# A change to a kernel

A Trainium2 kernel in raw Bass. Each change is traced through the code before it is run; then its result is given, and at the end why.

## The inputs

From the reference program:

~~~python
D_MODEL = 2048
BATCH = 1
SEQ = 256
DEPTH = 2
PLE_DIM = 256
POOL_EXPAND = 2
E_POOL = POOL_EXPAND * D_MODEL
POOL_WINDOWS = (2, 4, 8, 16)
N_POOL_GROUPS = len(POOL_WINDOWS)
G_POOL = E_POOL // N_POOL_GROUPS
N_HEADS = D_MODEL // 128
Q_RANK = 512
KV_RANK = 512
NOPE_DIM = 128
ROPE_DIM = 64
V_DIM = 128
QK_DIM = NOPE_DIM + ROPE_DIM
E_MLA = N_HEADS * V_DIM
ROPE_THETA = 10000.0
Q_BLOCK = 128
SM_SCALE = QK_DIM ** -0.5
NEG_INF = -1e30
EPS = 1e-6
N_POOL_LAYERS = (DEPTH + 1) // 2
N_MLA_LAYERS = DEPTH // 2
MLA_IN_DIM = Q_RANK + KV_RANK + ROPE_DIM + E_MLA
DEPTH_2 = 1
MEM_LEN = 256
HEAD_DIM = 64
A_WIDTH = 3 * D_MODEL // 8
A_HEADS = A_WIDTH // HEAD_DIM
A_PATTERNS = ((128, 1), (512, 4), (2048, 16))
B_WIDTH = D_MODEL // 4
B_HEADS = B_WIDTH // HEAD_DIM
BLOCK_Q = 128
C_HEADS = 4
C_VW = 3 * D_MODEL // 8
C_DV = C_VW // C_HEADS
C_DK = C_DV // 2
C_KW = C_HEADS * C_DK
C_GATE_RANK = 16
C_GATE_TAU = 16.0
C_CHUNK = 64
MIX_WIDTH = A_WIDTH + B_WIDTH + C_VW
def setup_inputs(seed=0):
    out = dict(first_inputs(seed))
    for name, value in second_inputs(seed + 1).items():
        if name != "x":
            out[name + "_2"] = value
    return out
def setup_inputs(seed=0):
    import zlib
    import numpy as np
    out = dict(_drawn_inputs(seed))
    spreads = {}
    factors = {'pool_scale': 2.949,
     'mla_q_norm': 4.87,
     'mla_kv_norm': 3.716,
     'ple_norm': 8.0,
     'mem_norm_2': 8.0,
     'f_bias_2': 64.0,
     'c_gate_b_2': 7.554,
     'c_norm_2': 5.779,
     'norm_cross_2': 8.0,
     'conv_b_2': 38.233,
     'norm_ffn_2': 8.0}
    for name, (base, spread) in spreads.items():
        noise = np.random.default_rng([zlib.crc32(name.encode()), seed]).standard_normal(out[name].shape)
        drawn = base * np.exp(spread * noise) if base else spread * noise
        out[name] = __import__('jax').numpy.asarray(drawn.astype(out[name].dtype))
    for name, factor in factors.items():
        out[name] = (out[name] * factor).astype(out[name].dtype)
    return out
~~~

## The kernel

This version passes the check below. Parts that the changes do not touch are left out, as marked.

~~~python
import math
from collections import defaultdict, namedtuple
from contextlib import ExitStack, contextmanager
import numpy as np
import concourse.bass as bass
from concourse import mybir
F32, F32R, I32 = mybir.dt.float32, mybir.dt.float32r, mybir.dt.int32
ACT = mybir.ActivationFunctionType
ALU = mybir.AluOpType
AXX = mybir.AxisListType.X
D = 2048
T = 256
KT = D // 128
NCH = D // 512
# ... lines 15 to 18 left out
Q_RANK = KV_RANK = 512
NOPE, ROPE, VD = 128, 64, 128
A_W, B_W, C_KW, C_VW = 768, 512, 384, 768
A_H, B_H, C_H, C_DK, C_DV = 12, 8, 4, 96, 192
Z_W = 3 * A_W + 3 * B_W + B_H + 2 * C_KW + 2 * C_VW + 16
# ... lines 24 to 35 left out
MIN_W = (Q_RANK + KV_RANK + ROPE + D) // 7
ZW = 480
Z_FIRST = [(8 * ZW, ZW), (12 * ZW, Z_W - 12 * ZW)] + [(c * ZW, ZW) for c in range(4)]
# ... lines 39 to 41 left out
LINEARS = [("pool", 160, 24), ("pool_out", 64, 4), ("proj0", 4, 4), ("gate0", 32, 4), ("mla_in", 24, 3), ("uq", 12, 6),
# ... lines 43 to 45 left out
CHUNKS_END = {n: sum(c for _, _, c in LINEARS[:k + 1]) for k, (n, _, _) in enumerate(LINEARS)}
# ... lines 47 to 57 left out
GAIN_TILES = {"pre0": 16, "pre1": 16, "ple0": 16, "ple1": 16, "pool_scale": 32, "q_norm": 4, "kv_norm": 4, "mix": 16,
              "cross": 16, "ffn": 16, "mem": 16, "conv_b": 43, "conv_w0": 43, "conv_w1": 43, "conv_w2": 43}
GAIN = {name: sum(list(GAIN_TILES.values())[:k]) for k, name in enumerate(GAIN_TILES)}
GAIN_COLS = sum(GAIN_TILES.values())
def laid_out(inputs):
    def features(a):
        return np.ascontiguousarray(a.T.reshape(-1, 128, a.shape[0]).transpose(1, 0, 2))
    columns = []
    for _, name, row in GAINS:
# ... lines 67 to 113 left out
    def add(self, name, k=1):
        self.n[name] = self.n.get(name, 0) + k
# ... lines 116 to 125 left out
def units_of(nkt, width=512):
# ... lines 127 to 130 left out
def build(nc, a, out):
# ... lines 132 to 134 left out
    def S(name):
        if name not in sems:
            sems[name] = ctx.enter_context(nc.semaphore(name))
        return sems[name]
# ... lines 139 to 157 left out
    sums = fixed("square_sums", [128, 16, 2, 4])
# ... lines 159 to 167 left out
    xh, xl = xhl[:, :, 0, :], xhl[:, :, 1, :]
# ... lines 169 to 218 left out
    LG_ = [arena(f"logits{j}", 7680 * j + 5632, [128, 512]) for j in range(4)]
# ... lines 220 to 223 left out
    KVM = 115456 - 512
    memt = arena("mem_tokens", 32768, [128, 2, D])
    memf = arena("mem_features", 49152, [128, KT, T])
    kvm = arena("mem_kv", KVM, [128, 2, 1024])
# ... lines 228 to 231 left out
    mix = arena("mixed", MIX0, [128, 2, D])
# ... lines 233 to 263 left out
    cqt = arena("cross_q", 32768, [128, 2, 512])
# ... lines 265 to 267 left out
    fgr = arena("ffn_gate", 113664, [128, 4, T])
# ... lines 269 to 275 left out
    ps = ctx.enter_context(nc.psum_tensor("ps", [128, 8, 512], F32))[:]
# ... lines 277 to 297 left out
    def tokens(ap):
        return ap.rearrange("(t p) n -> p t n", p=128)
# ... lines 300 to 304 left out
    def products(eng, linear, more=0):
        eng.wait_ge(S("w_used"), UNITS_END[linear] + RING + more)
    def evacuated(eng, linear):
        for back in (2, 1):
            c = CHUNKS_END[linear] - back
            eng.wait_ge(S(f"mm_free{c % 2}"), c // 2 + 2)
    def gate_columns_out(eng):
        for n in (CHUNKS_END["ckv"], CHUNKS_END["ckv"] + 1):
            eng.wait_ge(S(f"mm_free{n % 2}"), n // 2 + 2)
    def set_read(eng, n):
        eng.wait_ge(S(f"mm_free{n % 2}"), n // 2 + 2)
# ... lines 316 to 321 left out
    def chunk_out(eng, linear, c, of=4):
        n = CHUNKS_END[linear] - of + c
        eng.wait_ge(S(f"mm_free{n % 2}"), n // 2 + 2)
# ... lines 325 to 327 left out
    def gated(eng, n, chunks=4):
        eng.wait_ge(S("gated"), 2 + 4 * n + chunks)
# ... lines 330 to 336 left out
        before = None
# ... lines 338 to 353 left out
    def _(sp):
        t = Tally()
        def unit(src, kts, width):
# ... lines 357 to 362 left out
            sp.dma_start(dst, src).then_inc(S(f"raw_full{slot}"), 16)
            t.add("unit")
        def chunk(w, nkt, col, width=512):
            for kts in units_of(nkt, width):
                unit(w[:, kts[0]:kts[-1] + 1, bass.ds(col, width)], kts, width)
        def load(dst, src, sem):
            sp.dma_start(dst, src).then_inc(S(sem), 16)
# ... lines 370 to 398 left out
        def layer_end(n):
            for c in range(NCH):
                chunk(w_proj[n], 2, c * 512)
            columns(w_gate[n])
# ... lines 403 to 416 left out
        for col, width in Z_FIRST:
# ... lines 418 to 421 left out
        for col, width in Z_LAST:
            chunk(w_in2, KT, col, width)
        chunk(w_out2, KT, 0)
        def forget_rows(dst, heads, ones_row, sums, sem):
            n = heads.stop - heads.start
            load(dst[ones_row:ones_row + 1].rearrange("o h t -> o (h t)"), a["c_ones"][:, 0:n * T], sem)
            load(dst[1 - ones_row:2 - ones_row].rearrange("o h t -> o (h t)"), sums[heads, :], sem)
# ... lines 429 to 453 left out
    def _(pe):
# ... lines 455 to 462 left out
        def to_bank(src, f0, tiles=2):
            b = take_bank()
            for k in range(tiles):
                for tt in range(2):
                    f = f0 + k * 128
                    last = pe.transpose(TB(b)[:, k * 256 + tt * 128:k * 256 + tt * 128 + 128], src[:, tt, f:f + 128], ident)
            last.then_inc(S("t_full"), 1)
        def xpose(src, nkt, ready=None):
# ... lines 471 to 474 left out
        def last_banks(n):
            total = t.n["bank"]
            def ready(k):
                if k % 2 == 0:
                    g = total - n + k // 2
                    pe.wait_ge(S(f"t_free{g % 4}"), g // 4 + 2)
            return ready
        def chunk(xhi, xlo, nkt, width=512, ready=None):
            for _ in chunk_units(xhi, xlo, nkt, width, ready):
                pass
        def chunk_units(xhi, xlo, nkt, width=512, ready=None):
            s = t.n.get("chunk", 0) % 2
            pe.wait_ge(S(f"mm_free{s}"), t.at(f"set{s}", 1))
# ... lines 488 to 508 left out
        def feature_chunk(xs, nkt, banks, width=512, ready=None):
            s = t.n.get("chunk", 0) % 2
            pe.wait_ge(S(f"mm_free{s}"), t.at(f"set{s}", 1))
# ... lines 512 to 529 left out
        def feature_pairs(xhi, xlo, nkt, width=512, ready=None):
            s = t.n.get("chunk", 0) % 2
            pe.wait_ge(S(f"mm_free{s}"), t.at(f"set{s}", 1))
            for kts in units_of(nkt, width):
                slot = t.n.get("unit", 0) % RING
                pe.wait_ge(S("w_lo"), t.at("unit", RAW + 1))
                for n, k in enumerate(kts):
                    if ready:
                        ready(k)
                    for j in range(width // 128):
                        cols = slice(n * width + j * 128, n * width + j * 128 + 128)
# ... lines 541 to 544 left out
                        last = pe.matmul(dst, wl, xhi[:, k, :], start=False, stop=k == nkt - 1, skip_group_check=True)
                last.then_inc(S("w_used"), 1)
                t.add("unit")
# ... lines 548 to 574 stand in the diff
                    chunk(xhi, xlo, nkt, width, ready if c == 0 else None)
        def split_ready(name, before=0):
            return lambda k: pe.wait_ge(S(name), before + k // 2 + 1) if k % 2 == 0 else None
        ready = split_ready("x_split")
# ... lines 579 to 591 left out
        def pool_group(pooled, first=False):
            feature_chunk(xhl, KT, 0, ready=ready if first else None)
            feature_chunk(xhl, KT, 1, ready=square_sums if first else None)
            if first:
# ... lines 596 to 598 left out
            feature_chunk(phl, 8, 0, ready=pooled)
            feature_chunk(phl, 8, 1)
        pool_group(pooled_ready(1), True)
        with pe.Fori(0, WB - 1) as g, t.loop(g, WB - 1, unit=UNITS_POOL, chunk=6, set0=3, set1=3):
            pool_group(pooled_ready(g * 2 + 3))
# ... lines 604 to 618 stand in the diff
            if k == 8:
                chunk_out(pe, "mla_in", 1, of=3)
                xpose(lat[:, :, 0:512], 4)
                q_banks.append(last_banks(2))
        chunk(xh, xl, KT, MIN_W, q_latents)
        chunk(qlh, qll, 4, ready=q_banks[0])
        chunk_out(pe, "mla_in", 2, of=3)
        xpose(lat[:, :, 512:1024], 4)
        ready_kv = last_banks(2)
        for _ in range(2):
# ... lines 629 to 631 left out
        for tt in range(2):
            last = pe.transpose(TB(b)[0:64, tt * 128:tt * 128 + 128], kpe[:, tt, :], ident)
        last.then_inc(S("t_full"), 1)
        for _ in range(3):
            chunk(qlh, qll, 4)
        def head_chunk_units(chunks):
            for kind, c in chunks:
                if kind == "gate":
                    yield from chunk_units(xh, xl, KT, MIN_W)
                else:
                    yield from chunk_units(klh, kll, 4, ready=ready_kv if c == 0 else None)
        for n in range(BEFORE_HEADS):
            for _ in head_chunk_units(HEAD_CHUNKS[n:n + 1]):
# ... lines 645 to 707 left out
        def attention(parts, chunks):
# ... lines 709 to 734 left out
            def step(j, head):
# ... lines 736 to 741 left out
                if head(0):
                    s, (at, hd) = slot(j, 0), head(0)
                    B = TB(s)
                    if at is CROSS:
                        q_st, k_st = cqt[:, :, hd * 128:hd * 128 + 128], kvm[:, :, hd * 128:hd * 128 + 128]
# ... lines 747 to 759 left out
            banks_read(pe, t)
            over_heads(pe, t, parts, step, behind=3)
# ... lines 762 to 775 stand in the diff
                pe.wait_ge(S("rel_in"), 16 * A_H)
            b = take_bank()
            pe.matmul(TB(b), flip, relb[:, 2 * n:2 * n + 2, :].rearrange("p h n -> p (h n)"), start=True, stop=True).then_inc(S("t_full"), 1)
        chunk(xh, xl, KT, ZW)
        gate_columns_out(pe)
        b = take_bank()
        for tt in range(2):
            last = pe.transpose(TB(b)[0:16, tt * 128:tt * 128 + 128], z[:, tt, Z_GL:Z_GL + 16], ident)
        last.then_inc(S("t_full"), 1)
        chunk(xh, xl, KT, ZW)
        banks_read(pe, t)
        for tt in range(2):
            b = take_bank()
            pe.matmul(TB(b)[:, 0:C_KW], glt[:, tt * 128:tt * 128 + 128], w2a, start=True, stop=True).then_inc(S("t_full"), 1)
        chunk(xh, xl, KT, ZW)
# ... lines 791 to 794 left out
        chunk(xh, xl, KT, ZW)
        columns(turns=2, width=ZW)
        for _, width in Z_LAST:
            chunk(xh, xl, KT, width)
# ... lines 799 to 818 left out
        for tt in range(2):
            b = take_bank()
            tok = slice(tt * 128, tt * 128 + 128)
# ... lines 822 to 824 left out
        for lv in range(8):
# ... lines 826 to 828 left out
            for tt in range(2 if lv else 1):
                b = take_bank()
                ktok = slice(tt * 128, tt * 128 + 128)
                qtok = ktok if lv else slice(128, 256)
# ... lines 833 to 837 left out
        for hd in range(C_H):
            v0, v1 = (z[:, tt, Z_VC + hd * C_DV:Z_VC + (hd + 1) * C_DV] for tt in range(2))
            pe.matmul(ps[:, hd, 0:C_DV], gat[:, 0, hd, :], v0, start=True, stop=True)
            pe.matmul(ps[:, hd, C_DV:2 * C_DV], gat[:, 2, hd, :], v0, start=True, stop=False)
# ... lines 842 to 856 stand in the diff
                pe.wait_ge(S("ffn_diag"), 1)
                chunk_out(pe, "co", 3)
# ... lines 859 to 861 left out
        feature_chunk(xhl, KT, 1, ready=rstd_row)
# ... lines 863 to 871 left out
        for c in range(NCH):
            chunk(fyh, fyl, FKT, ready=None if c else y_ready)
        assert t.n["unit"] == TOTAL_UNITS and t.n["chunk"] == CHUNKS_END["down"], t.n
    @block.scalar
    def _(act):
        t = Tally()
        def hi(k):
            for _ in range(k):
                u = t.n.get("unit", 0)
                if t.reg is not None or u < TOTAL_UNITS:
                    slot = u % RAW
                    full = 16 * (u // RAW + 1)
                    act.wait_ge(S(f"raw_full{slot}"), t.reg * (t.per["unit"] * 16 // RAW) + full if t.reg is not None else full)
                    act.wait_ge(S("w_used"), t.at("unit", 1))
                    act.activation(w_hi[:, u % RING, :], raw[:, slot, :], ACT.Copy).then_inc(S("w_hi"), 1)
                t.add("unit")
        def chunk(units):
            hi(units)
            s = t.n.get("chunk", 0) % 2
            t.add("chunk")
            act.wait_ge(S("w_used"), t.at("unit", RING - LEAD))
            return s
        def skip(units):
            hi(units)
            t.add("chunk")
        def xpose_hi(dst, nkt, g0=None):
            for g in range(nkt // 2):
                act.wait_ge(S("t_full"), t.at("bank", 1))
                bank = TB(t.n["bank"] % 4)
                if g0 is None:
                    last = act.activation(dst[:, 2 * g:2 * g + 2, :], bank.rearrange("p (k n) -> p k n", n=T), ACT.Copy)
                else:
                    for k in range(2):
                        last = act.activation(dst[:, 2 * g + k, :], bank[:, k * 256:k * 256 + 256], ACT.Copy,
                                              scale=gain[:, g0 + 2 * g + k:g0 + 2 * g + k + 1])
                last.then_inc(S("x_hi"), 1)
                t.add("bank")
        def square(src, dst, scale=1.0, width=512):
            if t.n.get("junk"):
# ... lines 911 to 928 stand in the diff
                root(slot)
            s = t.n["chunk"] % 2
            t.add("chunk")
            act.wait_ge(S("w_used"), t.at("unit", RING - LEAD))
            if src is not None:
                act.wait_ge(S("rstd"), slot)
            return s
# ... lines 936 to 938 left out
        def read_out(s, dst, func=ACT.Copy, scale=None, width=512):
            for tt in range(2):
                last = act.activation(dst(tt), MM(s, tt)[:, 0:width], func, scale=1.0 if scale is None else rstd[:, scale, tt:tt + 1])
            last.then_inc(S(f"mm_free{s}"), 1)
        def from_bank(dst, src, *more):
            b = t.n["bank"] % 4
            act.wait_ge(S("t_full"), t.at("bank", 1))
            last = act.activation(dst, TB(b)[src], ACT.Copy)
            if more:
                last = act.activation(more[0], TB(b)[src], ACT.Copy, scale=more[1])
            last.then_inc(S(f"t_free{b}"), 1)
            t.add("bank")
        def split_hi(dst, src, g, g0):
            for k in range(2 * g, 2 * g + 2):
                last = act.activation(dst[:, k, :], src[:, k, :], ACT.Copy, scale=gain[:, g0 + k:g0 + k + 1])
            last.then_inc(S("x_hi"), 1)
# ... lines 955 to 972 left out
        def pooled_hi(g, c):
            act.wait_ge(S("pooled"), 2 * g + c + 1)
# ... lines 975 to 1027 left out
        act.wait_ge(S("y_done"), 2 * WB)
        y_hi(6)
        def mixer_chunk(s, slot, c):
# ... lines 1031 to 1042 stand in the diff
            act.wait_ge(S(f"ple_in{n}"), 16)
            act.activation(ph, pfeat, ACT.Copy).then_inc(S("x_hi"), 1)
        split_p(0)
        for c in range(NCH):
            mixer_chunk(chunk(16 if c else 13), 1, c)
            if c == 0:
# ... lines 1049 to 1056 stand in the diff
        for tt in range(2):
            last = latent(s, tt, 0, MIN_W, 0, 4, 0)
        last.then_inc(S(f"mm_free{s}"), 1)
        s = chunk(8)
        more = Q_RANK - MIN_W
        for tt in range(2):
            latent(s, tt, 0, more, MIN_W, 4, 1)
            last = latent(s, tt, more, MIN_W, Q_RANK, 5, 0)
        last.then_inc(S(f"mm_free{s}"), 1)
        hi(4)
        xpose_hi(qlh, 4, GAIN["q_norm"])
# ... lines 1068 to 1070 left out
        more = Q_RANK + KV_RANK - 2 * MIN_W
        for tt in range(2):
            latent(s, tt, 0, more, 2 * MIN_W, 5, 1)
            last = act.activation(kpe[:, tt, :], MM(s, tt)[:, more:more + ROPE], ACT.Copy, scale=rstd[:, 3, tt:tt + 1])
        last.then_inc(S("k_pe_out"), 1)
        for tt in range(2):
            last = act.activation(gm[:, tt, 0:GATE_FIRST], MM(s, tt)[:, more + ROPE:MIN_W], ACT.Silu, scale=rstd[:, 3, tt:tt + 1])
        last.then_inc(S(f"mm_free{s}"), 1)
        act.wait_ge(S("rstd"), 4)
        for c in range(6):
            read_out(chunk(2), lambda tt: qt[:, tt, c * 512:(c + 1) * 512], scale=4)
# ... lines 1082 to 1162 left out
        heads_done(act, "a")
        for c in range(NCH):
# ... lines 1165 to 1181 stand in the diff
            if n % 2:
                hi(1)
        z_out(chunk(5), *Z_FIRST[2])
        act.wait_ge(S("ones_set"), 2)
        from_bank(glt[0:16, :], (slice(0, 16), slice(0, 256)))
        z_out(chunk(8), *Z_FIRST[3])
# ... lines 1188 to 1190 left out
        act.activation(la, la, ACT.Exp, scale=-1.0).then_inc(S("gate_exp"), 1)
        act.wait_ge(S("gate_exp"), 1)
        act.activation(la, la, ACT.Ln, bias=1.0).then_inc(S("gate_exp"), 1)
        z_out(chunk(5), *Z_FIRST[4])
        from_bank(crow, (slice(0, B_H), slice(0, 256)), ncrow, -1.0)
        z_out(chunk(8), *Z_FIRST[5])
        with act.Fori(0, 2) as g, t.loop(g, 2, unit=16, chunk=2):
            for c in range(2):
                z_out(chunk(8), g * 2 * ZW + (c + 4) * ZW, ZW)
        for col, width in Z_LAST:
            z_out(chunk(8), col, width)
        attention([DILATED, FORGETTING])
        heads_done(act, "cross")
        for hd in range(C_H):
            act.wait_ge(S("t_full"), t.at("bank", 1))
            b = t.n["bank"] % 4
            act.activation(gq[:, hd, :], TB(b)[0:C_DK, 0:256], ACT.Copy, scale=C_DK ** -0.5)
            act.activation(gk[:, hd, :], TB(b)[0:C_DK, 256:512], ACT.Copy).then_inc(S(f"t_free{b}"), 1)
            t.add("bank")
        for lv in range(8):
# ... lines 1211 to 1214 left out
            act.activation(ge[s], ps[0:C_DK, 2 * s:2 * s + 2, :].rearrange("p b (h n) -> p (b h) n", h=2), ACT.Exp, scale=1.0 / 16.0)\
               .then_inc(S("gla_e"), 1)
        for tt in range(2):
            last = act.activation(mix[:, tt, A_W + B_W:D], z[:, tt, Z_RC:Z_RC + C_VW], ACT.Silu)
        last.then_inc(S("rc_silu"), 1)
        t.add("bank", 2 + 1 + 2 * 7)
        def gla_norm(g):
            if g == 0:
                act.wait_ge(S("gla_out_read"), 1)
                for tt in range(2):
                    act.activation(osq[:, tt], oc[:, tt], ACT.Square).then_inc(S("gla_squares"), 1)
            if g == 1:
                act.wait_ge(S("gla_ms"), 1)
# ... lines 1228 to 1244 stand in the diff
            t.add("conv")
        with act.Fori(0, 9) as g, t.loop(g, 9, unit=16, chunk=2, conv=1, part=2):
# ... lines 1247 to 1252 left out
        def square_out(c):
            chunk_out(act, "down", c)
            for tt in range(2):
                square(h[:, tt, c * 512:(c + 1) * 512], sums[:, 12, tt, c:c + 1])
        def y_hi(n):
            k = slice(8 * n, min(8 * n + 8, FKT))
# ... lines 1259 to 1289 left out
    def _(dve):
# ... lines 1291 to 1294 left out
        dve.sem_inc(S("gated"), 2)
# ... lines 1296 to 1302 left out
        def lo(k):
            for _ in range(k):
                u = t.n.get("unit", 0)
                if t.reg is not None or u < TOTAL_UNITS:
                    dve.wait_ge(S("w_hi"), t.at("unit", 1))
                    dve.tensor_tensor(w_lo[:, u % RING, :], raw[:, u % RAW, :], w_hi[:, u % RING, :].bitcast(F32), ALU.subtract)\
                       .then_inc(S("w_lo"), 1)
                t.add("unit")
        def chunk(units):
            lo(units)
            s = t.n.get("chunk", 0) % 2
            t.add("chunk")
            dve.wait_ge(S("w_used"), t.at("unit", RING - LEAD))
            return s
        def skip(units):
            lo(units)
            t.add("chunk")
        def xpose_lo(dst, hi_part, nkt, g0=None):
            for g in range(nkt // 2):
                dve.wait_ge(S("x_hi"), t.at("xh", 1))
                b = t.n["bank"] % 4
                if g0 is None:
                    k = slice(2 * g, 2 * g + 2)
                    last = dve.tensor_tensor(dst[:, k, :], TB(b).rearrange("p (k n) -> p k n", n=T), hi_part[:, k, :].bitcast(F32),
                                             ALU.subtract)
                else:
                    for k in range(2):
                        c = g0 + 2 * g + k
                        last = dve.scalar_tensor_tensor(dst[:, 2 * g + k, :], TB(b)[:, k * 256:k * 256 + 256], gain[:, c:c + 1],
                                                        hi_part[:, 2 * g + k, :].bitcast(F32), ALU.mult, ALU.subtract)
# ... lines 1333 to 1345 stand in the diff
            if slot is not None:
                norm(slot)
            s = t.n["chunk"] % 2
            t.add("chunk")
            return s
        def mean(slot, width, cols=NCH):
            link(dve.reduce_sum(ms[:, slot, :], sums[:, slot, :, 0:cols], AXX))
# ... lines 1353 to 1357 left out
        def norm(slot, width=D):
            dve.wait_ge(S(f"sums{slot}"), 1)
            mean(slot, width)
            inverse(slot)
        def split_lo(dst, hi_part, src, g, g0, sem):
            dve.wait_ge(S("x_hi"), t.at("xh", 1))
            for k in range(2 * g, 2 * g + 2):
                last = dve.scalar_tensor_tensor(dst[:, k, :], src[:, k, :], gain[:, g0 + k:g0 + k + 1], hi_part[:, k, :].bitcast(F32),
                                                ALU.mult, ALU.subtract)
            last.then_inc(S(sem), 1)
            t.add("xh")
# ... lines 1369 to 1383 left out
        for tt in range(2):
# ... lines 1385 to 1397 left out
        def chunk_sum(dst, banks):
# ... lines 1399 to 1403 left out
            dve.sem_inc(S(f"mm_free{n % 2}"), 1)
# ... lines 1405 to 1408 left out
        def mean_of_window(g):
# ... lines 1410 to 1414 left out
            dve.scalar_tensor_tensor(sw[:, :, PAD:], sw[:, :, PAD:], 1.0 / w, uw[:, :, PAD:], ALU.mult, ALU.subtract).then_inc(S("pooled"), 1)
        def pooled_lo(g, c):
            dve.wait_ge(S("pooled"), 2 * g + c + 1)
# ... lines 1418 to 1452 left out
        for g in range(WB):
# ... lines 1454 to 1458 left out
            if g == 0:
# ... lines 1460 to 1480 left out
                dve.wait_ge(S("pooled"), 1)
# ... lines 1482 to 1516 left out
        y_lo(6)
        def columns(turns=2, units=8):
# ... lines 1519 to 1525 stand in the diff
            def update(c):
                cols = slice(c * 512, c * 512 + 512)
                if n + c == 0:
                    dve.wait_ge(S("h_in"), 32)
                dve.wait_ge(S("post_gained"), 4 * n + c + 1)
                for tt in range(2):
                    last = dve.scalar_tensor_tensor(h[:, tt, cols], outt[:, tt, cols], rstd[:, slot, tt:tt + 1], h[:, tt, cols],
                                                    ALU.mult, ALU.add)
                last.then_inc(S(f"h_post{n}"), 1)
# ... lines 1535 to 1547 stand in the diff
                dve.wait_ge(S(f"mm_free{k % 2}"), k // 2 + 2)
                if c < NCH - 1:
                    gate_times_proj(c)
                    add_gated(c)
# ... lines 1552 to 1555 left out
        def add_gated(c):
# ... lines 1557 to 1559 left out
            last.then_inc(S("gated"), 1)
        def last_gated(g):
            if g == 0:
                gate_times_proj(NCH - 1)
            if g == 1:
                add_gated(NCH - 1)
# ... lines 1566 to 1571 left out
        def latent_norm(slot, c):
            chunk_out(dve, "mla_in", c, of=3)
            mean(slot, Q_RANK, 2)
            inverse(slot)
        def split_p():
            dve.wait_ge(S("x_hi"), t.at("xh", 1))
            dve.tensor_tensor(pl, pfeat, ph.bitcast(F32), ALU.subtract).then_inc(S("p_split"), 1)
            t.add("xh")
# ... lines 1580 to 1587 stand in the diff
        lo(3)
        latent_norm(4, 1)
        skip(1)
        skip(2)
# ... lines 1592 to 1595 left out
        xpose_lo(kll, klh, 4, GAIN["kv_norm"])
        for c in range(1, 6):
            skip(2)
# ... lines 1599 to 1602 left out
        for tt in range(2):
# ... lines 1604 to 1611 left out
        skip(4)
        skip(2)
        skip(2)
# ... lines 1615 to 1643 left out
        def attention(parts):
            def logits(j, head):
                s, (at, hd) = slot(j, 1), head(1)
                dve.wait_ge(S("at_S"), t.at("at", j))
                scale = at.d ** -0.5
                for q, (c0, nk) in enumerate(((0, at.keys0), (at.keys0, 256))):
                    src, dst = ps[:, s, c0:c0 + nk], LG_[s][:, c0:c0 + nk]
                    if at is CROSS:
                        last = dve.tensor_scalar(dst, src, scale, None, ALU.mult)
                    else:
                        mask = relb[:, bass.ds(hd, 1), :].rearrange("p o n -> p (o n)") if at is DILATED else causal
                        last = dve.scalar_tensor_tensor(dst, src, scale, mask[:, 256 - nk:256], ALU.mult, ALU.add)
# ... lines 1656 to 1659 left out
            def output(j, head):
# ... lines 1661 to 1663 left out
                for q in range(2):
                    src, scale = ps[:, s, q * at.dv:q * at.dv + at.dv], prc[:, s, q:q + 1]
                    dst, col = {"a": (mix, 0), "b": (mix, A_W), "cross": (cot, 0)}[at.name]
                    last = dve.tensor_scalar(dst[:, q, bass.ds(hd * at.dv + col, at.dv)], src, scale, None, ALU.mult)
# ... lines 1668 to 1673 left out
            over_heads(dve, t, parts, step, behind=3, chain=8)
        first_chunk()
# ... lines 1676 to 1686 stand in the diff
        t.add("bank")
        skip(8)
        gate_columns_out(dve)
        link(dve.tensor_tensor(la[:, :, C_KW:C_KW + B_H], z[:, :, Z_FL:Z_FL + B_H], fbias.unsqueeze(1).broadcast_to([128, 2, B_H]), ALU.add))
        for tt in range(2):
# ... lines 1692 to 1702 left out
        skip(5)
        t.add("bank")
        skip(8)
        columns(2)
        for _ in Z_LAST:
            skip(8)
        evacuated(dve, "z")
        products(dve, "z")
# ... lines 1711 to 1717 left out
        def attn_part(tt, lv, first=False):
            dve.wait_ge(S("t_full"), t.at("bank", 1))
            b = t.n["bank"] % 4
            src = TB(b).rearrange("p (h n) -> p h n", h=C_H)
# ... lines 1722 to 1729 left out
        for tt in range(2):
# ... lines 1731 to 1744 left out
        for tt in range(2):
            last = dve.tensor_copy(oc[:, tt], ps[:, 0:4, tt * C_DV:(tt + 1) * C_DV])
        link(last)
        dve.sem_inc(S("gla_out_read"), 1)
        def gla_norm(g):
# ... lines 1750 to 1755 left out
            if g == 1:
# ... lines 1757 to 1759 left out
                for tt in range(2):
                    for hd in range(C_H):
                        n = tt * C_H + hd
                        mc = mix[:, tt, A_W + B_W + hd * C_DV:A_W + B_W + (hd + 1) * C_DV]
                        last = dve.scalar_tensor_tensor(mc, oc[:, tt, hd, :], cst[:, 2, n:n + 1], mc, ALU.mult, ALU.mult)
                last.then_inc(S("mix_ready"), 1)
        def add_chunk(s, col):
            for tt in range(2):
                hc = h[:, tt, bass.ds(col, 512)]
                last = dve.tensor_tensor(hc, hc, MM(s, tt), ALU.add)
            last.then_inc(S(f"mm_free{s}"), 1)
        s = first_chunk(between=gla_norm)
# ... lines 1772 to 1784 stand in the diff
        link(last)
        dve.sem_inc(S("ffn_diag"), 1)
# ... lines 1787 to 1791 left out
        dve.wait_ge(S(f"mm_free{gate_columns % 2}"), gate_columns // 2 + 2)
        def by_frow(x, nt):
            link(dve.tensor_tensor(x[:, 0:nt, :], x[:, 0:nt, :], frow.unsqueeze(1).broadcast_to([128, nt, T]), ALU.mult))
        def conv(nt, tile):
            col = lambda name, k: gain[:, bass.ds(tile + (GAIN[name] + k), 1)]
            by_frow(fgr, nt)
            lo(1)
            for k in range(nt):
                last = dve.tensor_scalar(fcv[:, k, :], fgr[:, k, :], col("conv_w2", k), col("conv_b", k), ALU.mult, ALU.add)
            link(last)
            lo(1)
            for k in range(nt):
                last = dve.scalar_tensor_tensor(fcv[:, k, 1:T], fgr[:, k, 0:T - 1], col("conv_w1", k), fcv[:, k, 1:T], ALU.mult, ALU.add)
            link(last)
            lo(1)
            for k in range(nt):
                last = dve.scalar_tensor_tensor(fcv[:, k, 2:T], fgr[:, k, 0:T - 2], col("conv_w0", k), fcv[:, k, 2:T], ALU.mult, ALU.add)
# ... lines 1809 to 1814 left out
        def up_sum(dst, banks, nt):
# ... lines 1816 to 1820 left out
            dve.sem_inc(S(f"mm_free{s}"), 1)
# ... lines 1822 to 1883 left out
        dve.wait_ge(S("final_gained"), NCH)
        for tt in range(2):
# ... lines 1886 to 1889 left out
    def _(pool):
# ... lines 1891 to 1895 left out
        def stage(part, first=None):
# ... lines 1897 to 1900 left out
            def step(j, head):
# ... lines 1902 to 1906 left out
                if at is FORGETTING and head(4):
# ... lines 1908 to 1910 left out
                if at is FORGETTING and head(4):
                    if t.reg is not None and j == 0:
# ... lines 1913 to 1916 left out
                elif at is FORGETTING and j == 3:
# ... lines 1918 to 1924 left out
        def load(dst, src, sem):
            pool.dma_start(dst, src).then_inc(S(sem), 16)
        def layer_end(n):
            if n == 0:
                products(pool, "pool", 8)
            else:
                heads_done(pool, "a")
            load(pgain, a["post_norm"][n:n + 1, :].broadcast_to([128, D]), f"post_gain_in{n}")
# ... lines 1933 to 1938 stand in the diff
                last.then_inc(S("post_gained"), 1)
        load(posi, a["positions"].rearrange("o (t p) -> p (o t)", p=128), "pos_in")
        load(freqs, a["c_freq"].broadcast_to([128, 32]), "pos_in")
        load(ident, a["c_ident"], "ident_in")
        load(edge.rearrange("p w n -> p (w n)"), a["c_edge"].broadcast_to([128, 64]), "edge_in")
        load(causal, a["c_causal"], "causal_in")
        load(pfeat, a["p_features"][0], "ple_in0")
        pool.wait_ge(S("x_squared"), 1)
        for tt in range(2):
            load(h[:, tt, :], a["x"][0, tt * 128:(tt + 1) * 128, :], "h_in")
        layer_end(0)
        products(pool, "proj0")
        pool.sem_inc(S("at_stage"), HEADS)
        t.add("at", HEADS)
# ... lines 1953 to 1960 stand in the diff
        load(relone, a["c_rel"], "rel_tables")
        load(flip, a["c_flip"], "rel_tables")
        pool.wait_ge(S("ones_set"), 2)
        load(reltab[0:BUCKETS, :], a["rel_table_2"], "rel_tables")
        load(w2a[0:16, :], a["c_gate_w2_2"][0], "hyb_in")
        load(w2a[16:17, :], a["c_gate_b_2"], "hyb_in")
        load(fbias, a["f_bias_2"].broadcast_to([128, B_H]), "hyb_in")
        load(trio, a["c_trio"], "hyb_in")
        pool.wait_ge(S("rel_out"), 16)
        for hd in range(A_H):
            load(relb[:, hd, :], bass.AP(tensor=rel_scratch.tensor, offset=hd * 384, ap=[[1, 128], [1, 256]]), "rel_in")
        stage(DILATED, lambda j: chunk_out(pool, "z", 5, of=13))
        stage(FORGETTING)
        heads_done(pool, "b")
        load(gmask.rearrange("p l n -> p (l n)"), a["c_masks"], "gla_in")
        load(dmat.rearrange("p l n -> p (l n)"), a["c_decay"], "gla_in")
        load(cnb, a["c_norm_2"].broadcast_to([128, C_DV]), "gla_in")
        pool.wait_ge(S("gla_in"), 48)
        pool.wait_ge(S("rc_silu"), 1)
        mc8 = mix[:, :, A_W + B_W:D].rearrange("p t (h n) -> p t h n", n=C_DV)
        for tt in range(2):
            last = pool.tensor_tensor(mc8[:, tt], mc8[:, tt], cnb.unsqueeze(1).broadcast_to([128, C_H, C_DV]), ALU.mult)
        last.then_inc(S("rc_gate"), 1)
        products(pool, "up")
        load(fgain, a["norm_final_2"].unsqueeze(0).broadcast_to([128, D]), "final_gain_in")
        pool.wait_ge(S("final_gain_in"), 16)
        for c in range(NCH):
# ... lines 1988 to 2011 left out
~~~

## The check

Each version is built for the chip and then run in the instruction-level simulator with its race detector on. The run must end, and the outputs must be finite and agree with the reference within bounds. A version can fail by a data race, a semaphore race, a deadlock, NaN or inf, wrong values, a read of memory that it has not written, or a refusal by the build. The simulator fills memory that was never written with NaN and refuses most reads of bytes that still belong to an earlier tile. The race detector takes semaphore waits and drains, with what follows from them, as order. Queue order serves between TensorE's matmuls and transposes, except in the row-tile case below; on another engine it does not order a compute instruction's write after an earlier compute instruction's read, whatever the distance. It also counts as data races, when nothing orders them, two engines on one PSUM bank and 32-partition quadrant, reads included; two matmuls from different row tiles of one tiling mode into one bank and quadrant; and two Pool instructions in which different Q7 cores both read or both write the same 16 partitions, the cores being counted from each operand's start partition. A wait on an engine's compute instruction covers its earlier compute instructions. Most reads of SBUF or PSUM bytes last written under another tensor's name are refused, padding included.

## Change 1, to the kernel above

~~~diff
--- before.py
+++ after.py
@@ -548,27 +548,32 @@
             t.add("chunk")
             t.add(f"set{s}")
             return s
-        def first_chunk(src, source_ready=None, width=512, banks_ready=None, run=chunk):
-            first = t.n["bank"]
-            def turn(g):
-                if source_ready:
-                    source_ready(g)
-                to_bank(src, g * 256)
+        def first_chunk(src, source_ready=None, width=512, banks_ready=None, run=chunk, early=0):
+            first = t.n["bank"] - early
             def ready(k):
                 if k % 2 == 0:
-                    if k // 2 + 3 < KT // 2:
-                        turn(k // 2 + 3)
+                    if early <= k // 2 + 3 < KT // 2:
+                        turn(src, source_ready, k // 2 + 3)
                     n = first + k // 2
                     pe.wait_ge(S(f"t_free{n % 4}"), n // 4 + 2)
-            for g in range(3):
-                turn(g)
+            for g in range(early, 3):
+                turn(src, source_ready, g)
             if banks_ready:
                 banks_ready()
             run(xh, xl, KT, width, ready)
-        def linear(src, source_ready=None, banks_ready=None):
-            first_chunk(src, source_ready, banks_ready=banks_ready)
-            for _ in range(3):
-                chunk(xh, xl, KT)
+        def turn(src, source_ready, g):
+            if source_ready:
+                source_ready(g)
+            to_bank(src, g * 256)
+        def early_turns(src, source_ready, n):
+            def ready(k):
+                if k % 2 == 0 and 2 <= k <= 2 * n:
+                    turn(src, source_ready, k // 2 - 1)
+            return ready
+        def linear(src, source_ready=None, banks_ready=None, early=0, last=None):
+            first_chunk(src, source_ready, banks_ready=banks_ready, early=early)
+            for c in range(3):
+                chunk(xh, xl, KT, ready=last if c == 2 else None)
         def columns(xhi=xh, xlo=xl, nkt=KT, turns=2, ready=None, width=512):
             with pe.Fori(0, turns) as g, t.loop(g, turns, unit=2 * len(units_of(nkt)), chunk=2, set0=1, set1=1):
                 for c in range(2):
@@ -604,15 +609,20 @@
         pe.wait_ge(S("ident_in"), 16)
         ready_ple = split_ready("p_split")
         columns(yh, yl, 32, ready=lambda k: pe.wait_ge(S("y_lo"), Y_PIECES.index(k) + 1) if k in Y_PIECES else None)
-        def layer_end(n, ready_ple):
+        def layer_end(n, ready_ple, last):
+            updated = lambda g: pe.wait_ge(S(f"h_post{n}"), g // 2 + 1)
             for c in range(NCH):
                 chunk(ph, pl, 2, ready=ready_ple if c == 0 else None)
-            if n == 0:
-                last = CHUNKS_END["pool"] - 1
-                pe.wait_ge(S(f"mm_free{last % 2}"), last // 2 + 2)
-            linear(h, lambda g: pe.wait_ge(S(f"h_post{n}"), g // 2 + 1))
-        layer_end(0, ready_ple)
-        first_chunk(h, lambda g: gated(pe, 0, g // 2 + 1), MIN_W)
+                if c == 2:
+                    if n == 0:
+                        pooled = CHUNKS_END["pool"] - 1
+                        pe.wait_ge(S(f"mm_free{pooled % 2}"), pooled // 2 + 2)
+                    for g in range(2):
+                        turn(h, updated, g)
+            linear(h, updated, early=2, last=last)
+        updated0 = lambda g: gated(pe, 0, g // 2 + 1)
+        layer_end(0, ready_ple, early_turns(h, updated0, 6))
+        first_chunk(h, updated0, MIN_W, early=6)
         chunk(xh, xl, KT, MIN_W)
         q_banks = []
         def q_latents(k):
@@ -762,14 +772,15 @@
             pe.wait_ge(S("at_done"), t.at("at", 4))
         ready_ple = split_ready("p_split", 1)
         linear(gm)
-        layer_end(1, ready_ple)
+        layer_end(1, ready_ple, None)
         chunk(xh, xl, KT, ready=split_ready("mem_split"))
-        chunk(xh, xl, KT)
         pe.wait_ge(S("rel_tables"), 16 * 3)
         pe.wait_ge(S("hyb_in"), 16 * 4)
         b = take_bank()
         pe.matmul(TB(b)[0:A_H, 0:384], reltab, relone, start=True, stop=True).then_inc(S("t_full"), 1)
-        first_chunk(h, lambda g: gated(pe, 1, g // 2 + 1), Z_FIRST[0][1])
+        updated1 = lambda g: gated(pe, 1, g // 2 + 1)
+        chunk(xh, xl, KT, ready=early_turns(h, updated1, 6))
+        first_chunk(h, updated1, Z_FIRST[0][1], early=6)
         chunk(xh, xl, KT, Z_FIRST[1][1])
         for n in range(A_H // 2):
             if n == 0:
@@ -842,15 +853,18 @@
             last = pe.matmul(ps[:, hd, C_DV:2 * C_DV], gat[:, 1, hd, :], v1, start=False, stop=True)
         last.then_inc(S("gla_o"), 1)
         linear(mix, lambda g: pe.wait_ge(S("mix_ready"), 1) if g == (A_W + B_W) // 256 else None,
-               lambda: pe.wait_ge(S("gla_out_read"), 1))
-        first_chunk(h, lambda g: chunk_out(pe, "out2", g // 2))
+               lambda: pe.wait_ge(S("gla_out_read"), 1), last=early_turns(h, lambda g: chunk_out(pe, "out2", g // 2), 6))
+        first_chunk(h, lambda g: chunk_out(pe, "out2", g // 2), early=6)
         evacuated(pe, "cq")
         attention([CROSS], "cq")
         xpose(cot, 4)
         ready = last_banks(2)
         for c in range(NCH):
-            chunk(xh, xl, 4, ready=ready if c == 0 else None)
-        first_chunk(h, lambda g: chunk_out(pe, "co", g // 2), run=feature_pairs)
+            chunk(xh[:, 12:16], xl[:, 12:16], 4, ready=ready if c == 0 else None)
+            if c:
+                for g in (2 * c - 2, 2 * c - 1):
+                    turn(h, lambda g: chunk_out(pe, "co", g // 2), g)
+        first_chunk(h, lambda g: chunk_out(pe, "co", g // 2), run=feature_pairs, early=6)
         banks_read(pe, t)
         def rstd_row(k):
             if k == 8:
@@ -911,18 +925,34 @@
                 act.wait_ge(S("junk_written"), t.at("junk"))
             act.activation(junk[:, 0:width], src, ACT.Square, scale=scale, accum_out=dst).then_inc(S("junk_written"), 1)
             t.add("junk")
-        def first_chunk(g0=None, src=None, slot=None, between=None, features=None):
+        def group(g, g0=None, src=None, slot=None, features=None):
+            if features is None:
+                xpose_hi(xh[:, 2 * g:2 * g + 2, :], 2, None if g0 is None else g0 + 2 * g)
+            else:
+                split_hi(xh, features, g, g0)
+            if src is not None:
+                c, tt = g // 2, g % 2
+                square(src[:, tt, c * 512:(c + 1) * 512], sums[:, slot, tt, c:c + 1])
+        def early_groups(n, *args, ready=None, **kw):
+            hi(2)
+            for g in range(n):
+                if ready:
+                    ready(g)
+                group(g, *args, **kw)
+                hi(1)
+            hi(6 - n)
+        def chunk_with(groups):
+            groups()
+            return chunk(0)
+        def first_chunk(g0=None, src=None, slot=None, between=None, features=None, early=0, ready=None):
             for g in range(KT // 2):
-                if features is None:
-                    xpose_hi(xh[:, 2 * g:2 * g + 2, :], 2, None if g0 is None else g0 + 2 * g)
-                else:
-                    split_hi(xh, features, g, g0)
+                if g >= early:
+                    if ready:
+                        ready(g)
+                    group(g, g0, src, slot, features)
                 hi(1)
                 if between:
                     between(g)
-                if src is not None:
-                    c, tt = g // 2, g % 2
-                    square(src[:, tt, c * 512:(c + 1) * 512], sums[:, slot, tt, c:c + 1])
             if src is not None:
                 act.wait_ge(S("junk_written"), t.at("junk"))
                 act.sem_inc(S(f"sums{slot}"), 1)
@@ -1031,12 +1061,15 @@
             for tt in range(2):
                 square(MM(s, tt), sums[:, slot, tt, c:c + 1])
             read_out(s, lambda tt: outt[:, tt, c * 512:(c + 1) * 512])
-        def layer_end(n, slot):
+        def layer_end(n, slot, next_groups):
             root(slot)
             for c in range(NCH):
                 read_out(chunk(1), lambda tt: proj[:, tt, c * 512:(c + 1) * 512])
+                if c == 2:
+                    for g in range(2):
+                        group(g, GAIN[f"ple{n}"], h, slot + 1)
             for c in range(NCH):
-                s = first_chunk(GAIN[f"ple{n}"], h, slot + 1) if c == 0 else chunk(8)
+                s = first_chunk(GAIN[f"ple{n}"], h, slot + 1, early=2) if c == 0 else chunk(8) if c < 3 else chunk_with(next_groups)
                 act.wait_ge(S("gated"), 4 * n + c + 1)
                 read_out(s, lambda tt: sig[:, c % 2, tt, :], ACT.Sigmoid, scale=slot + 1)
         def split_p(n):
@@ -1049,8 +1082,8 @@
                 act.wait_ge(S("rope_reduced"), 2)
                 act.activation(rc_sin, ang, ACT.Sin)
                 act.activation(rc_cos, red, ACT.Sin).then_inc(S("rope_tables"), 1)
-        layer_end(0, 1)
-        s = first_chunk(GAIN["pre1"], h, 3)
+        layer_end(0, 1, lambda: early_groups(6, GAIN["pre1"], h, 3))
+        s = first_chunk(GAIN["pre1"], h, 3, early=6)
         def latent(s, tt, c0, c1, col, slot, part):
             square(MM(s, tt)[:, c0:c1], sums[:, slot, tt, part:part + 1], rstd[:, 3, tt:tt + 1], c1 - c0)
             return act.activation(lat[:, tt, col:col + c1 - c0], MM(s, tt)[:, c0:c1], ACT.Copy, scale=rstd[:, 3, tt:tt + 1])
@@ -1165,17 +1198,21 @@
             mixer_chunk(chunk(8) if c else first_chunk(), 6, c)
             if c == 0:
                 split_p(1)
-        layer_end(1, 6)
-        act.wait_ge(S("mem_in"), 32)
-        s = first_chunk(GAIN["mem"], memt, 8, features=memf)
-        for c in range(2):
-            read_out(chunk(8) if c else s, lambda tt: kvm[:, tt, c * 512:(c + 1) * 512], scale=8)
+        def gate1_units(g):
+            products(act, "gate1", g - 7)
+        def memory_groups():
+            act.wait_ge(S("mem_in"), 32)
+            early_groups(6, GAIN["mem"], memt, 8, memf, ready=gate1_units)
+        layer_end(1, 6, memory_groups)
+        s = first_chunk(GAIN["mem"], memt, 8, features=memf, early=6, ready=gate1_units)
+        read_out(s, lambda tt: kvm[:, tt, 0:512], scale=8)
         from_bank(relrow, (slice(0, A_H), slice(0, 384)))
         banks_read(act, t)
         act.dma_start(rel_scratch, relrow).then_inc(S("rel_out"), 16)
+        read_out(chunk_with(lambda: early_groups(6, GAIN["mix"], h, 9)), lambda tt: kvm[:, tt, 512:1024], scale=8)
         def z_out(s, col, width):
             read_out(s, lambda tt: z[:, tt, bass.ds(col, width)], scale=9, width=width)
-        z_out(first_chunk(GAIN["mix"], h, 9), *Z_FIRST[0])
+        z_out(first_chunk(GAIN["mix"], h, 9, early=6), *Z_FIRST[0])
         z_out(chunk(8), *Z_FIRST[1])
         for n in range(A_H // 2):
             from_bank(relb[:, 2 * n:2 * n + 2, :].rearrange("p h n -> p (h n)"), (slice(0, 128), slice(0, 512)))
@@ -1228,17 +1265,20 @@
                 act.activation(cst[:, 1, :], cst[:, 0, :], ACT.Sqrt).then_inc(S("gla_root"), 1)
         act.wait_ge(S("gla_o"), 1)
         first_chunk(between=gla_norm)
-        for c in range(1, NCH):
+        for c in range(1, NCH - 1):
             skip(8)
-        products(act, "out2")
-        read_out(first_chunk(GAIN["cross"], h, 10), lambda tt: cqt[:, tt, :], scale=10)
+        early_groups(6, GAIN["cross"], h, 10)
+        t.add("chunk")
+        read_out(first_chunk(GAIN["cross"], h, 10, early=6), lambda tt: cqt[:, tt, :], scale=10)
         attention([CROSS])
         heads_done(act, "end")
-        xpose_hi(xh, 4)
+        xpose_hi(xh[:, 12:16], 4)
         for c in range(NCH):
             skip(2)
-        products(act, "co")
-        read_out(first_chunk(GAIN["ffn"], h, 11), lambda tt: fgr[:, 2 * tt:2 * tt + 2, :].rearrange("p k n -> p (k n)"))
+            if c:
+                for g in (2 * c - 2, 2 * c - 1):
+                    group(g, GAIN["ffn"], h, 11)
+        read_out(first_chunk(GAIN["ffn"], h, 11, early=6), lambda tt: fgr[:, 2 * tt:2 * tt + 2, :].rearrange("p k n -> p (k n)"))
         def silu_conv(nt):
             act.wait_ge(S("conv_done"), t.at("conv", 1))
             act.activation(fcv[:, 0:nt, :], fcv[:, 0:nt, :], ACT.Silu).then_inc(S("conv_silu"), 1)
@@ -1333,13 +1373,22 @@
                 last.then_inc(S(f"t_free{b}"), 1)
                 t.add("bank")
                 t.add("xh")
-        def first_chunk(g0=None, slot=None, between=None, features=None, sem=None):
+        def group(g, g0=None, features=None, sem=None):
+            k = slice(2 * g, 2 * g + 2)
+            if features is None:
+                xpose_lo(xl[:, k, :], xh[:, k, :], 2, None if g0 is None else g0 + 2 * g)
+            else:
+                split_lo(xl, xh, features, g, g0, sem)
+        def early_groups(n, *args):
+            lo(2)
+            for g in range(n):
+                group(g, *args)
+                lo(1)
+            lo(6 - n)
+        def first_chunk(g0=None, slot=None, between=None, features=None, sem=None, early=0):
             for g in range(KT // 2):
-                k = slice(2 * g, 2 * g + 2)
-                if features is None:
-                    xpose_lo(xl[:, k, :], xh[:, k, :], 2, None if g0 is None else g0 + 2 * g)
-                else:
-                    split_lo(xl, xh, features, g, g0, sem)
+                if g >= early:
+                    group(g, g0, features, sem)
                 lo(1)
                 if between:
                     between(g)
@@ -1519,7 +1568,7 @@
             with dve.Fori(0, turns) as g, t.loop(g, turns, unit=2 * units, chunk=2):
                 for c in range(2):
                     skip(units)
-        def layer_end(n, slot, mixer):
+        def layer_end(n, slot, mixer, *next_groups):
             evacuated(dve, mixer)
             mean(slot, D)
             inverse(slot)
@@ -1535,13 +1584,19 @@
             update(0)
             skip(1)
             update(1)
-            for c in range(3):
+            for c in range(2):
                 skip(1)
-            first_chunk(GAIN[f"ple{n}"], slot + 1, lambda g: update(g + 2) if g < 2 else None)
+            for g in range(2):
+                group(g, GAIN[f"ple{n}"])
+            skip(1)
+            first_chunk(GAIN[f"ple{n}"], slot + 1, lambda g: update(g + 2) if g < 2 else None, early=2)
             evacuated(dve, f"proj{n}")
             for c in range(NCH):
                 if c:
-                    lo(8)
+                    if c == NCH - 1:
+                        early_groups(6, *next_groups)
+                    else:
+                        lo(8)
                     t.add("chunk")
                 dve.wait_ge(S("w_used"), t.at("unit", RING - LEAD))
                 k = t.n["chunk"] - 1
@@ -1580,8 +1635,8 @@
         split_p()
         for c in range(NCH):
             skip(16 if c else 13)
-        layer_end(0, 1, "pool_out")
-        first_chunk(GAIN["pre1"], 3, last_gated)
+        layer_end(0, 1, "pool_out", GAIN["pre1"])
+        first_chunk(GAIN["pre1"], 3, last_gated, early=6)
         skip(8)
         lo(4)
         xpose_lo(qll, qlh, 4, GAIN["q_norm"])
@@ -1676,11 +1731,12 @@
         split_p()
         for c in range(1, NCH):
             skip(8)
-        layer_end(1, 6, "mla_out")
-        first_chunk(GAIN["mem"], 8, last_gated, memf, "mem_split")
-        skip(8)
+        layer_end(1, 6, "mla_out", GAIN["mem"], memf, "mem_split")
+        first_chunk(GAIN["mem"], 8, last_gated, memf, "mem_split", early=6)
         t.add("bank")
-        first_chunk(GAIN["mix"], 9)
+        early_groups(6, GAIN["mix"])
+        t.add("chunk")
+        first_chunk(GAIN["mix"], 9, early=6)
         skip(8)
         t.add("bank", A_H // 2)
         skip(8)
@@ -1772,13 +1828,20 @@
         dve.wait_ge(S("w_used"), t.at("unit", RING - LEAD))
         add_chunk(s, 0)
         for c in range(1, NCH):
-            add_chunk(chunk(8), c * 512)
-        first_chunk(GAIN["cross"], 10)
+            if c == NCH - 1:
+                early_groups(6, GAIN["cross"])
+                add_chunk(chunk(0), c * 512)
+            else:
+                add_chunk(chunk(8), c * 512)
+        first_chunk(GAIN["cross"], 10, early=6)
         attention([CROSS])
-        xpose_lo(xl, xh, 4)
+        xpose_lo(xl[:, 12:16], xh[:, 12:16], 4)
         for c in range(NCH):
             add_chunk(chunk(2), c * 512)
-        first_chunk(GAIN["ffn"], 11)
+            if c:
+                for g in (2 * c - 2, 2 * c - 1):
+                    group(g, GAIN["ffn"])
+        first_chunk(GAIN["ffn"], 11, early=6)
         dve.memset(fones, 1.0)
         for tt in range(2):
             last = dve.tensor_scalar(diag[:, tt, :], ident, rstd[:, 11, tt:tt + 1], None, ALU.mult)
@@ -1933,6 +1996,9 @@
             pool.wait_ge(S(f"post_gain_in{n}"), 16)
             for c in range(NCH):
                 chunk_out(pool, ("pool_out", "mla_out")[n], c)
+                if n == 1 and c == 0:
+                    load(memf, a["mem_features"], "mem_in")
+                    load(memt, tokens(a["mem_2"][0]), "mem_in")
                 cols = slice(c * 512, c * 512 + 512)
                 for tt in range(2):
                     last = pool.tensor_tensor(outt[:, tt, cols], outt[:, tt, cols], pgain[:, cols], ALU.mult)
@@ -1953,8 +2019,6 @@
         heads_done(pool, "a")
         load(pfeat, a["p_features"][1], "ple_in1")
         layer_end(1)
-        load(memf, a["mem_features"], "mem_in")
-        load(memt, tokens(a["mem_2"][0]), "mem_in")
         gated(pool, 1)
         pool.memset(reltab, 1.0).then_inc(S("ones_set"), 1)
         pool.memset(glt, 1.0).then_inc(S("ones_set"), 1)
~~~

### Trace

1. Hunks in order.
   - PE helpers: `first_chunk` gains `early`; new `turn` and `early_turns`; `linear` gains `last`.
   - PE `layer_end`: two turns on `h` after the third projection chunk, and six during the last gate0 chunk.
   - PE memory section: the `relrow` matmul moves ahead of memory chunk 1, which carries six turns.
   - PE out2, cross and co: early turns; co operands move to `xh[:, 12:16]`.
   - ACT helpers: `group`, `early_groups`, `chunk_with`; squares move before `hi(1)`.
   - ACT `layer_end`, pre1, memory, mix, cross and ffn calls; `products(act, "out2")` and `products(act, "co")` removed.
   - DVE: matching helpers and calls.
   - Pool: `memf` and `memt` loads move to after mla_out chunk 0.

2. Index arithmetic of `early=6`. `first = t.n["bank"] - 6`, so `first` is the bank number of turn 0. `range(6, 3)` is empty. In `ready(k)`, `6 <= k // 2 + 3 < 8` holds at k=6 (turn 6) and k=8 (turn 7). `early_turns` issues turn 0 at k=2, turn 2 at k=6 and turn 5 at k=12. Eight turns in total, each once. With `early=2`, turn 2 comes in front, then turns 3 to 7 at k=0 to 8. The wait for k=0 is on turn 0's bank in both cases.

3. Does an early group overwrite `xh` that PE still reads? Turn g is issued at k=2g+2, after the matmuls of k=2g and 2g+1. ACT waits on `t_full` before writing `xh[:, 2g:2g+2]`. The Trainium skill's tensor engine page says matmuls start and complete in program order, and the check lets a wait cover earlier instructions, so those reads are finished. DVE writes `xl` after `x_hi`, which follows. DVE's older reads of `xh` reach PE through `t_free`, or through `mem_split` where the memory groups filled `xh`. Closed for transposed sources, and this also replaces the removed `products` waits.

4. Memory groups use no transpose. `products(act, "gate1", g - 7)` waits for UNITS_END + RING + g - 7. The last gate chunk has 8 units of two k each. g=0 needs one unit used (k 0,1), g=5 needs six (k up to 11), g=7 needs all eight. Each `w_used` increment is on a unit's last matmul. DVE follows `x_hi`, and `mem_split` rises eight times, once per group. The overwrite is ordered.

5. Unit counts. ACT `early_groups(6)`: hi(2), six hi(1), hi(0) = 8. DVE the same with `lo`. `chunk_with` then calls `chunk(0)`, which adds the chunk and no units. DVE's `t.add("chunk")` stands beside each early call. DVE projection skips: 1 + 2 + 1 = 4. ACT out2: one first chunk, two skips, one added = 4. The counts agree.

6. Could the slots deadlock? In the last gate0 chunk turn 4 needs turn 0's bank, freed by DVE group 0. DVE needs lo(2), hence ACT hi(2), hence only units older by the ring. PE needs `w_lo` of units already ahead by LEAD. Turn 4 also needs gated chunk 3, `add_gated(2)`, which DVE issues in iteration c=2 before `early_groups`. ACT's c=2 read-out likewise precedes its early groups. Turn 6 needs `add_gated(3)`, which `last_gated` issues at g=1, before group 6. PE first needs group 6 at k=12, with six units used by then, so the six preceding `hi(1)` calls can run. No cycle.

7. Projection turns. At c=2 PE waits `h_post{n}` ≥ 1, from `update(0)`. That is earlier in DVE's order than groups 0 and 1. ACT reads chunk 2 before its groups. Turn 4 needs `update(2)`, issued at g=0 of DVE's first chunk. For n=0 the pooled-chunk wait now stands before the turns, so the banks remain guarded.
   Does `ph` share bytes with `xh`? In layer 1 `split_p(1)` writes `ph` while mla_out still reads `xh` for three chunks, so the passing code requires them apart. `outt` and `proj` are likewise live when `xh` is filled for gate chunks.

8. Squares of `h`. Group g reads token half g%2, columns of chunk g//2. The PE turn waited for that whole chunk's update, and ACT's `t_full` carries the order. Columns 1536 on are read only by groups 6 and 7. For out2, turn 4 waits on chunk 2's `mm_free`; DVE adds chunk 2 before its early groups. The `junk` waits remain in `square`.

9. Cross output. Xpose groups land in tiles 12 to 15; co reads those same tiles through both slices. Turns 0,1 follow chunk 1 and wait for co 0; turns 2,3 wait for co 1; turns 4,5 wait for co 2. DVE runs `add_chunk` for c before that c's groups. Bank positions after two xpose banks: turns 0,1 take the next two, turns 2,3 reuse the xpose banks, turn 4 needs group 0 freed, which follows turn 0. Tiles 12 to 15 are rewritten only by groups 6 and 7, whose turns follow all co matmuls. Holds.

10. Relrow order. PE: memory chunk 0, relrow bank, mix turns. ACT: first chunk, `from_bank`, mix early groups. DVE: `t.add("bank")`, early groups. Consistent. The tables wait on Pool's `gated(pool, 1)`, satisfied by `last_gated` in the memory first chunk; nothing there needs memory chunk 1. The second `kvm` half is now written after the relrow DMA is issued, but formerly `kvm` was complete before `relrow` was written and stayed live for cross attention, so they do not share bytes.

11. Pool loads. `memt` fills 32768 to 49152, `memf` 49152 to 65536. Pool waits for mla_out chunk 0's `mm_free`, given by ACT after its read-out. Chunk 0 needs all 16 tiles, so all `gm` transposes and everything DVE did before its `t_free` increments are done. Formerly the loads waited for chunk 3 only, so buffers live afterwards (`outt`, `proj`, `ph`) are outside the range. What newly overlaps? ACT and DVE reading `pfeat` in `split_p(1)` after chunk 0. The address of `pfeat` is in left-out lines; no printed line puts it in this range. ACT's first access waits `mem_in` ≥ 32, both loads in full.

12. New operands: slices of existing SBUF views, same dtypes, same engines; no new tensor. Riskiest new access is the moved memory load, closed on the printed lines by `chunk_out` for mla_out chunk 0. Next is the in-place refill of `xh`, closed by `t_full` behind the matmuls. No fault follows from the printed code, so the forecast is a pass, with residual doubt over unseen addresses.

Verdict before the run: it passes the check (chance of passing: 82 in 100).

### Result

The version passed the check. It also gave the right result on a Trainium2 chip.

## Why change 1 passed

A near version failed with a data race:

~~~text
RaceCondition: Single-core race (core 0)
WRITE(mem_tokens_139) without proper synchronization with prior op READ(pool_y_lo_79) which is PE instruction #2951, but this WRITE is only synchronized with PE instructions through #2948. The current op is SDMA packets on SWDGE queue 0 (qPoolDynamic) engines 0,1,2,3,4,5,6,7,8,9,10,11,12,13,14,15 (#10 on engine 0).
Prior Instruction I-3935 :  PE Matmult out=[dt.float32@ps_set:[[4096, 128], [1, 512]]] in=[dt.float32r@w_hi_50_set:[[4096, 128], [1, 512]], dt.float32r@pool_y_lo_79_set:[[8192, 128], [1, 128]]] start_tensor_calc=False stop_tensor_calc=False tile_size=(128, 128) tile_position=(0, 0) 
[cut]
~~~

From that version to this one:

~~~diff
--- before.py
+++ after.py
@@ -1997,5 +1997,5 @@
             for c in range(NCH):
                 chunk_out(pool, ("pool_out", "mla_out")[n], c)
-                if n + c == 1:
+                if n == 1 and c == 0:
                     load(memf, a["mem_features"], "mem_in")
                     load(memt, tokens(a["mem_2"][0]), "mem_in")
~~~

The tightest place is Pool's early refill of the memory arenas. `memt` occupies bytes 32768 to 49152 per partition. `if n == 1 and c == 0:` allows the two loads only in layer 1, after `chunk_out(pool, ("pool_out", "mla_out")[n], c)` has waited for mla_out chunk 0. That chunk consumes all 16 transposed tiles of `gm`.

The near version differs only in `if n + c == 1:`. It is true at n=0, c=1 as well as at n=1, c=0. The first case starts the loads after pool_out chunk 1, while chunks 2 and 3 still multiply the pooled halves. The message shows this: WRITE of `mem_tokens_139` against READ of `pool_y_lo_79` by PE instruction #2951, ordered only through #2948. The deciding rule comes from the code's loop guard and the message: a wait on one output chunk covers that chunk's matmuls, not those of the next chunks on the same operand.

The refill of `xh` also holds. Turn g comes at k=2g+2, and ACT waits `t_full` before writing tiles 2g and 2g+1. The memory groups have no transpose, so `products(act, "gate1", g - 7)` orders them instead.

The trace in hindsight. The forecast was right. Step 11 decided it by placing the load after mla_out chunk 0, but it never evaluated the guard for n=0, which is what the near version breaks.

Step 5 is false in "DVE's `t.add("chunk")` stands beside each early call": at out2 DVE uses `add_chunk(chunk(0), c * 512)`, and the add is inside `chunk`. The count is unchanged. The other numbers recount correctly, among them turns at k=2 to 12, waits of one to six used units, and 1 + 2 + 1 = 4 projection skips.

Steps 7, 10 and 11 infer disjoint addresses from left-out lines; the passing run settles for the checker that no such overlap raced, `pfeat` included.

To carry over. When a load into reused SBUF moves inside a loop shared by layers, evaluate its guard for every layer and chunk pair, and check that the awaited chunk is the last reader of every tensor on those bytes, not merely one of several chunks sharing an operand.
